# A change to a kernel

A Trainium2 kernel in raw Bass. Each change is traced through the code before it is run; then its result is given, and at the end why.

## The inputs

From the reference program:

~~~python
D_MODEL = 1024
BATCH = 1
SEQ = 1024
DEPTH = 1
DEC_BATCH = 1
DEC_SEQ = 32
PAST_LEN = 1024
CHUNK = 64
D_MIX = D_MODEL
D_RET = D_MIX // 2
H_RET = 4
DK_RET = D_RET // H_RET
DV_RET = DK_RET
D_CONV = D_MIX - D_RET
CONV_W = 3
D_IN = 4 * D_RET + 3 * D_CONV
ROPE_THETA = 10000.0
RMS_EPS = 1e-6
PEER_HEADS = 8
N_KEYS = 128
N_EXPERTS = N_KEYS * N_KEYS
PEER_TOPK = 16
D_KEY = 256
D_KEY_HALF = D_KEY // 2
PEER_BLOCK = 256
kernel_name = "hybrid_retention_shortconv_peer_stream_step"
_drawn_inputs = setup_inputs
def setup_inputs(seed: int = 0) -> dict:
    key = jax.random.key(seed)
    ks = jax.random.split(key, 16)
    nrm = jax.random.normal
    f32 = jnp.float32
    return {
        "x_prompt": nrm(ks[0], (BATCH, SEQ, D_MODEL), f32),
        "x_sample": nrm(ks[1], (DEC_BATCH, DEC_SEQ, D_MODEL), f32),
        "state_ret": nrm(ks[2], (DEPTH, DEC_BATCH, H_RET, DK_RET, DV_RET), f32),
        "state_conv": nrm(ks[3], (DEPTH, DEC_BATCH, CONV_W - 1, D_CONV), f32),
        "norm_mix_g": 1.0 + 0.02 * nrm(ks[4], (DEPTH, D_MODEL), f32),
        "w_in": nrm(ks[5], (DEPTH, D_MODEL, D_IN), f32) * D_MODEL ** -0.5,
        "conv_w": nrm(ks[6], (DEPTH, CONV_W, D_CONV), f32) * CONV_W ** -0.5,
        "w_out": nrm(ks[7], (DEPTH, D_MIX, D_MODEL), f32) * D_MIX ** -0.5,
        "norm_ffn_g": 1.0 + 0.02 * nrm(ks[8], (DEPTH, D_MODEL), f32),
        "peer_wq": nrm(ks[9], (DEPTH, D_MODEL, PEER_HEADS * D_KEY), f32) * D_MODEL ** -0.5,
        "peer_keys1": nrm(ks[10], (DEPTH, PEER_HEADS, N_KEYS, D_KEY_HALF), f32) * D_KEY_HALF ** -0.5,
        "peer_keys2": nrm(ks[11], (DEPTH, PEER_HEADS, N_KEYS, D_KEY_HALF), f32) * D_KEY_HALF ** -0.5,
        "peer_u": nrm(ks[12], (DEPTH, N_EXPERTS, D_MODEL), f32) * D_MODEL ** -0.5,
        "peer_v": nrm(ks[13], (DEPTH, N_EXPERTS, D_MODEL), f32) * PEER_HEADS ** -0.5,
        "norm_final_g": 1.0 + 0.02 * nrm(ks[14], (D_MODEL,), f32),
    }
def setup_inputs(seed=0):
    import zlib
    import numpy as np
    out = dict(_drawn_inputs(seed))
    spreads = {}
    factors = {'norm_ffn_g': 2.89, 'norm_final_g': 2.874}
    for name, (base, spread) in spreads.items():
        noise = np.random.default_rng([zlib.crc32(name.encode()), seed]).standard_normal(out[name].shape)
        drawn = base * np.exp(spread * noise) if base else spread * noise
        out[name] = __import__('jax').numpy.asarray(drawn.astype(out[name].dtype))
    for name, factor in factors.items():
        out[name] = (out[name] * factor).astype(out[name].dtype)
    return out
~~~

## The kernel

This version passes the check below. Parts that the changes do not touch are left out, as marked.

~~~python
from contextlib import ExitStack
import concourse.bass as bass
from concourse import mybir
F32 = mybir.dt.float32
I32 = mybir.dt.int32
U32 = mybir.dt.uint32
ALU = mybir.AluOpType
ACT = mybir.ActivationFunctionType
AX_X = mybir.AxisListType.X
P = 128
D = 1024
KC = D // P
SEQ = 1024
DEC = 32
TOK = SEQ + DEC
TILES = SEQ // P
SAMPLE = TILES
H = 4
RET = H * P
CH = (D - RET) // P
PH = 8
BLK = 2 * PH
NK = 128
TOPK = 16
STEPS = PH * TOPK
QUADS = P // DEC
TOTAL = TILES * STEPS + STEPS // QUADS
RING = 7
BUFFERS = 3
UNIT = 256
# ... lines 31 to 33 left out
LOWEST = -3.0e38
GROUPS = [(0, 1), (2, 3), (4, 5), (6, 7, SAMPLE)]
ORDERS = [(0, 1), (2, 3), (4, 5), (SAMPLE, 6, 7)]
RANK = {t: r for r, t in enumerate(t for order in ORDERS for t in order)}
FIRST = -2 * STEPS
# ... lines 39 to 49 left out
def width(j):
    return sum(rows_of(t) for t in GROUPS[j])
# ... lines 52 to 59 left out
def mix_at(t):
    j = group_of(t)
    if t == 1:
        return 4
    return conv_at(j) + (24 if j in (1, 2) else 4) + MIX_EVERY * place(t)
def out_at(t):
    j = group_of(t)
    return max(mix_at(t) + 22, conv_at(j) + USE_EVERY * CONV_UNITS + 2 + 10 * place(t))
def x_turn_at(t):
    if t < 2:
        return first_use_at(0) - 4 + 16 * t
    return first_use_at(group_of(t)) - 10 + 4 * place(t)
# ... lines 72 to 78 stand in the diff
def x_turn(t):
    return [x[1:] for x in TURNS].index((t, "x"))
def last_turn_at(j):
    return max(x[0] for x in TURNS if group_of(x[1]) == j and x[2] == "xn")
PASSES = [(0, 0, (0,), -130, 4, 0), (0, 1, (0,), -106, 4, 0), (0, 2, (0,), 12, 3, 1), (0, 3, (0,), 22, 2, 1)]
PASSES += [(0, h, (0, 1), 43 + 14 * (h - 4), 3, 0) for h in range(4, PH)]
PASSES += [(0, h, (1,), 96 + 7 * h, 3, 0) for h in range(4)]
for j in range(1, len(GROUPS)):
    PASSES += [(j, h, GROUPS[j], last_turn_at(j) + 5 + 15 * h, 2, 0) for h in range(PH)]
SCORES = [(h, t) for _, h, tiles, *_ in PASSES for t in tiles]
CHOICES = [c for c in SCORES if c[1] != SAMPLE] + [c for c in SCORES if c[1] == SAMPLE]
def score(h, t):
    return SCORES.index((h, t))
def pick(h, t):
    return CHOICES.index((h, t))
# ... lines 94 to 99 left out
def keys_at(h, t):
    n = pass_of(h, t)
    return copy_at(n) + 1 + (3 if t == SAMPLE else 7 * PASSES[n][2].index(t))
def scores_at(h, t):
    return keys_at(h, t) + (1 if PASSES[pass_of(h, t)][4] > 2 else 2)
def choose_at(h, t):
    if (h, t) == (1, 0):
        return 0
    return choose_at(PH - 1, t - 1) + 7 * (h + 1) if t == SAMPLE else scores_at(h, t) + 1
# ... lines 109 to 115 stand in the diff
    return sum(keys_at(h, t) < slot for h, t in SCORES)
def turns_before(slot):
    return sum(x[0] < slot for x in TURNS)
def uses_of(j):
    out = []
# ... lines 121 to 145 left out
def taken_all(j):
    flat = [x[0] for u in USES[:j + 1] for x in u]
    by_act = sum(k in ("ret", "C") for k in flat)
    return by_act, len(flat) - by_act
# ... lines 150 to 169 left out
def layer_kernel(nc, xT, x, w_ret, w_conv, w_out, wq, keysT, uv, g_mix, g_ffn, g_fin, conv_par,
                 ret_state, cos_sin, decay_p, decay_s, edge_p, edge_s, block_decay, ident, sel, iota,
                 y, out_ret_p, out_ret_s, out_conv_p, out_conv_s):
    with ExitStack() as ctx:
        def sb(name, shape, dt=F32):
            return ctx.enter_context(nc.sbuf_tensor(name, shape, dt))
        def sem(name):
            return ctx.enter_context(nc.semaphore(name))
        wide = max(width(j) for j in range(len(GROUPS)))
        ring = sb("ring", [P, RING, 2 * D])
        w_out_sb = sb("w_out_sb", [P, KC, D])
        keys_sb = sb("keys_sb", [P, BLK, NK])
# ... lines 182 to 184 left out
        conv_out = sb("conv_out", [P, CH, wide])
# ... lines 186 to 190 left out
        top_v = sb("top_v", [P, 2, TOPK])
        top_i = sb("top_i", [P, 2, TOPK], U32)
        top_f = sb("top_f", [P, 2, TOPK])
        best_v = sb("best_v", [P, TOPK])
        best_i = sb("best_i", [P, TOPK], U32)
        half_i = sb("half_i", [P, TOPK, 2], U32)
        half_f = sb("half_f", [P, TOPK, 2])
        pick_f = sb("pick_f", [P, TOPK])
        idx = sb("idx", [P, 4, STEPS], I32)
        gate = sb("gate", [P, 4, STEPS])
        reduced = sb("reduced", [P, 2, PH])
        x1 = sb("x1", [P, 2, D])
        xn = sb("xn", [P, 3, D])
        dots = sb("dots", [P, RING])
        weights = sb("weights", [P, RING])
        g_ffn_sb = sb("g_ffn_sb", [P, D])
        g_fin_sb = sb("g_fin_sb", [P, D])
        ident_sb = sb("ident_sb", [P, P])
        iota_sb = sb("iota_sb", [P, TOPK])
# ... lines 210 to 214 left out
        state_p = sb("state_p", [P, H, P])
        state_s = sb("state_s", [P, H, P])
        eps_sb = sb("eps_sb", [P, 1])
# ... lines 218 to 220 left out
        stat = sb("stat", [P, 10])
# ... lines 222 to 228 left out
        pairs = pairs_left[:, 0, :].rearrange("p (i j) -> p i j", i=TOPK)
        left = pairs_left[:, 1, :]
        hot = pairs_left[:, :, :].rearrange("p a b -> p (a b)")
        sum_T = [xn[:, t % 3, :].rearrange("p (k t) -> p k t", k=KC) for t in range(TILES + 1)]
        folded_T = xn[:, 0, 0:KC * DEC].rearrange("p (k t) -> p k t", k=KC)
# ... lines 234 to 245 left out
        def gatedT_of(t):
            return vg_of(t)[:, RET:].rearrange("p (h c) -> p h c", h=H)
        def x1_of(t):
            return x1[:, t % 2, :] if t < SAMPLE else xn_in[:, 0:D]
        def xn_of(t):
            return xn[:, t % 3, :] if t < SAMPLE else xn_in[:, D:2 * D]
# ... lines 252 to 263 left out
        expert_sum = ctx.enter_context(nc.psum_tensor("expert_sum", [P, D], F32))
        x1_ps = ctx.enter_context(nc.psum_tensor("x1_ps", [P, D], F32))
        tp = ctx.enter_context(nc.psum_tensor("tp", [P, 2, 512], F32))
        mm = ctx.enter_context(nc.psum_tensor("mm", [P, 2, 512], F32))
        def bank_of(j, q):
            b = bank_index(j, q)
            return expert_sum[:, (b - 1) * 512:b * 512] if b else mm[:, 1, :]
        def pass_width(n):
            return sum(rows_of(t) for t in PASSES[n][2])
        def query_bank(n, s):
            w = pass_width(n)
            return mm[:, PASSES[n][5], s * 2 * P:s * 2 * P + w] if w <= 2 * P else mm[:, s, 0:w]
        def queryT(n, s):
            w = pass_width(n)
            if w <= 2 * P:
                return qT[:, s * 2 * P:s * 2 * P + w]
            return conv_tmp[:, 0, 0:w] if s else qT[:, 0:w]
        def xnT_of_first():
            return qk_of(0).rearrange("p (k c) -> p k c", k=KC)
        def xnT_of_pass(n):
            j, h, tiles = PASSES[n][:3]
            if tiles == (0,):
                return xnT_of_first()
            at = column(tiles[0])
            return xnT_of_group(j)[:, :, at:at + pass_width(n)]
        consts_in, w_out_in, keys_in, par_in, g_mix_in = (sem("consts_in"), sem("w_out_in"), sem("keys_in"),
# ... lines 290 to 295 stand in the diff
        x_in = [sem("x_in0"), sem("x_in1"), sem("x_in2")]
        cs_in, cs_second_in = sem("cs_in"), sem("cs_second_in")
        state_in = sem("state_in")
        state_out = sem("state_out")
        tails_ready, tails_out = sem("tails_ready"), sem("tails_out")
        x_squared, x_scaled = sem("x_squared"), sem("x_scaled")
        projected, act_took, dve_took = sem("projected"), sem("act_took"), sem("dve_took")
        TAKEN = dict(act=act_took, dve=dve_took)
        silu_done, rotated, qkT_ready, qkT_copied = (sem("silu_done"), sem("rotated"), sem("qkT_ready"),
                                                     sem("qkT_copied"))
        scores_ready, decayed_ready, ret_ready = sem("scores_ready"), sem("decayed_ready"), sem("ret_ready")
        ret_squared, ret_rooted, gated = sem("ret_squared"), sem("ret_rooted"), sem("gated")
        gatedT_ready, gatedT_copied = sem("gatedT_ready"), sem("gatedT_copied")
        wout_done, x1_ready, x1_squared, xn_ready = (sem("wout_done"), sem("x1_ready"), sem("x1_squared"),
                                                     sem("xn_ready"))
        xnT_ready, xnT_copied = sem("xnT_ready"), sem("xnT_copied")
        queried, query_copied, keyed, keyed_copied = (sem("queried"), sem("query_copied"), sem("keyed"),
                                                      sem("keyed_copied"))
        scores_read, exp_in, exp_done, chosen, gate_ready = (sem("scores_read"), sem("exp_in"), sem("exp_done"),
                                                             sem("chosen"), sem("gate_ready"))
# ... lines 316 to 318 left out
        slot_free = sem("slot_free")
        dotted, gelu_done, weighed, scaled = sem("dotted"), sem("gelu_done"), sem("weighed"), sem("scaled")
        sum_started, sum_copied, folded, sum_back = (sem("sum_started"), sem("sum_copied"), sem("folded"),
                                                     sem("sum_back"))
        sum_squared, sum_stat, y_ready = sem("sum_squared"), sem("sum_stat"), sem("y_ready")
# ... lines 324 to 328 left out
        def wait(eng, s, value):
            if value > 0:
                eng.wait_ge(s, value)
# ... lines 332 to 335 left out
        def started(*generators):
            return [[g, FIRST - 1] for g in generators]
        def bc(ap, axis, n):
            ap = ap.unsqueeze(axis)
            shape = list(ap.shape)
            shape[axis] = n
            return ap.broadcast_to(shape)
# ... lines 343 to 353 left out
        def end_of(t):
            return min((t + 1) * STEPS, TOTAL)
# ... lines 356 to 361 left out
        def _(sp):
# ... lines 363 to 459 left out
            programs = started(load_first(), load_stream(), load_consts(),
# ... lines 461 to 467 left out
            for t in range(TILES - 2, TILES + 1):
                y_stored(sp, t)
        @block.gpsimd
        def _(pool):
            for g in range(TOTAL):
                t, k = tile_of(g)
# ... lines 474 to 480 stand in the diff
                else:
                    pool.wait_ge(projected, use_at(0, "ret", g, 1) + 1)
                rows = idx[:, 1 if t == SAMPLE else t % 4, k:k + 1]
                pool.indirect_dma_start(ring[:, g % RING, :], None, uv,
                                        bass.IndirectOffsetOnAxis(ap=rows, axis=0)).then_inc(landed[g % RING], 16)
        @block.scalar
        def _(act):
# ... lines 488 to 490 left out
            act.activation(stat[:, 8:9], eps_sb[:, :], ACT.Sqrt).then_inc(root_table, 1)
            def norm(t):
# ... lines 493 to 502 left out
                act.activation(vg_of(t)[0:n, :], x_of(t)[0:n, :], ACT.Square,
                               accum_out=stat[0:n, 8:9]).then_inc(x_squared, 1)
                act.wait_ge(x_squared, 2 * r + 1)
                act.activation(stat[0:n, 8:9], stat[0:n, 8:9], ACT.Sqrt, bias=eps_sb[0:n, :],
                               scale=1.0 / D).then_inc(x_squared, 1)
            def projection(j):
                for q, (kind, unit, t, slot) in enumerate(USES[j]):
                    if kind not in ("ret", "C"):
                        continue
                    yield slot if slot in range(4) else slot + 4
                    act.wait_ge(projected, USES_BEFORE[j] + q + 1)
                    bank = bank_of(j, q)
                    if kind == "C":
                        if unit:
                            act.wait_ge(dve_took, taken(j, q - 1)[1])
                        act.activation(gate_c[:, 0:width(j)], bank[:, 0:width(j)], ACT.Copy).then_inc(act_took, 1)
                        continue
                    n, at = rows_of(t), (unit % 4) * UNIT
                    if unit in (0, 4):
                        wait(act, x1_ready, GROUPS[j][0])
                        if t == SAMPLE:
                            act.wait_ge(sum_started, 5)
                            y_stored(act, 3)
                    dst = qk_of(t) if unit < 4 else vg_of(t)
                    act.activation(dst[0:n, at:at + UNIT], bank[0:n, 0:UNIT], ACT.Copy).then_inc(act_took, 1)
            def retention(t):
                n, r, j = rows_of(t), RANK[t], group_of(t)
                at = mix_at(t)
                yield at
                act.wait_ge(act_took, taken(j, use_at(j, "ret", RET_UNITS - 1, t))[1])
                g = vg_of(t)[0:n, RET:]
                act.activation(g, g, ACT.Silu).then_inc(silu_done, 1)
                yield at + 5
                for i in range(2):
                    act.wait_ge(qkT_ready, 2 * r + i + 1)
                    act.activation(qkT[:, i * H:(i + 1) * H, 0:n],
                                   tp[:, i, :].rearrange("p (h c) -> p h c", h=H)[:, :, 0:n],
                                   ACT.Copy).then_inc(qkT_copied, 1)
                yield at + 16
                act.wait_ge(ret_squared, r + 1)
                act.activation(stat[0:n, 0:H], stat[0:n, 0:H], ACT.Sqrt, bias=eps_sb[0:n, :],
                               scale=1.0 / P).then_inc(ret_rooted, 1)
                yield at + 20
                act.wait_ge(gatedT_ready, r + 1)
                act.activation(gatedT_of(t)[:, :, 0:n], mm[:, 0, :].rearrange("p (h c) -> p h c", h=H)[:, :, 0:n],
                               ACT.Copy).then_inc(gatedT_copied, 1)
            def out(t):
# ... lines 550 to 555 stand in the diff
                act.activation(xn_of(t)[0:n, :], x1_of(t)[0:n, :], ACT.Square,
                               accum_out=stat[0:n, 4:5]).then_inc(x1_squared, 1)
                act.wait_ge(x1_squared, 2 * r + 1)
                act.activation(stat[0:n, 4:5], stat[0:n, 4:5], ACT.Sqrt, bias=eps_sb[0:n, :],
                               scale=1.0 / D).then_inc(x1_squared, 1)
            def turn_round(c):
                slot, t, of = TURNS[c]
# ... lines 563 to 569 left out
                for i in range(2):
                    yield slot + 2 + i
                    act.wait_ge(xnT_ready, 2 * c + i + 1)
                    act.activation(dst[:, i * 4:(i + 1) * 4, :],
                                   tp[:, i, :].rearrange("p (h c) -> p h c", h=4)[:, :, 0:n],
                                   ACT.Copy).then_inc(xnT_copied, 1)
# ... lines 576 to 584 stand in the diff
                                       ACT.Copy).then_inc(query_copied, 1)
                    else:
                        for s in range(2):
# ... lines 588 to 598 stand in the diff
                for t, first, last in GATES:
                    n = rows_of(t)
                    yield choose_at(last, t) + 6
                    act.wait_ge(exp_in, pick(last, t) + 1)
                    g = gate[0:n, t % 4, first * TOPK:(last + 1) * TOPK]
                    act.activation(g, g, ACT.Exp).then_inc(exp_done, 1)
            def quads():
                yield QUADS_AT
                y_stored(act, 5)
                act.wait_ge(xn_ready, RANK[SAMPLE] + 1)
                for q in range(QUADS):
                    act.activation(xn[q * DEC:(q + 1) * DEC, 2, :], xn_of(SAMPLE)[0:DEC, :],
                                   ACT.Copy).then_inc(quads_xn, 1)
# ... lines 612 to 617 stand in the diff
                yield end_of(t) + 3
                act.wait_ge(sum_back, t + 1)
                act.activation(xn[0:n, t % 3, :], x1_ps[0:n, :], ACT.Square,
                               accum_out=stat[0:n, 6:7]).then_inc(sum_squared, 1)
                act.wait_ge(sum_squared, 2 * t + 1)
                act.activation(stat[0:n, 6:7], stat[0:n, 6:7], ACT.Sqrt, bias=eps_sb[0:n, :],
                               scale=1.0 / D).then_inc(sum_squared, 1)
            programs = started(*[finish(t) for t in range(TILES + 1)],
# ... lines 626 to 652 left out
        def _(pe):
# ... lines 654 to 662 left out
            def projection(j):
                xnj = xn_of_group(j)
                w = width(j)
                for q, (kind, unit, t, slot) in enumerate(USES[j]):
# ... lines 667 to 677 left out
                    if kind == "ret":
# ... lines 679 to 681 left out
                        for k in range(KC):
# ... lines 683 to 685 left out
                            ins = pe.matmul(bank[0:n, 0:UNIT], xnj[:, k, at:at + n], weight[:, k, :],
                                            start=(k == 0), stop=(k == KC - 1))
                    else:
                        if unit == 0:
                            pe.wait_ge(xnT_copied, 2 * x_turn(ORDERS[j][-1]) + 2)
                        if unit % 2 == 0:
                            item = item_in("conv", j, unit // 2).rearrange("p (u k n) -> p u k n", u=2, k=KC)
                        for k in range(KC):
                            yield slot + k // 3
                            ins = pe.matmul(bank[:, 0:w], item[:, unit % 2, k, :], xnj[:, k, :],
                                            start=(k == 0), stop=(k == KC - 1))
                    ins.then_inc(projected, 1)
            def retention(t):
                n, r, j = rows_of(t), RANK[t], group_of(t)
                at = mix_at(t)
# ... lines 701 to 707 stand in the diff
                    for h in range(H):
                        ins = pe.transpose(tp[:, i, h * P:h * P + n], rot[0:n, i * H + h, :], ident_sb[0:n, 0:n])
                    ins.then_inc(qkT_ready, 1)
                yield at + 6
                pe.wait_ge(qkT_copied, 2 * r + 2)
                wait(pe, query_copied, copies_before(at))
                for h in range(H):
                    ins = pe.matmul(mm[0:n, 0, h * P:h * P + n], qkT[:, H + h, 0:n], qkT[:, h, 0:n],
                                    start=True, stop=True)
                ins.then_inc(scores_ready, 1)
# ... lines 718 to 721 left out
                for h in range(H):
# ... lines 723 to 726 left out
                    ins = pe.matmul(tp[:, 1, h * P:(h + 1) * P], k_dec_of(t)[0:n, h, :], v, start=True, stop=True)
                ins.then_inc(ret_ready, 1)
                yield at + 18
                pe.wait_ge(gated, r + 1)
                for h in range(H):
                    ins = pe.transpose(mm[:, 0, h * P:h * P + n], ret_o[0:n, h, :], ident_sb[0:n, 0:n])
                ins.then_inc(gatedT_ready, 1)
            def out(t):
                n, r, j = rows_of(t), RANK[t], group_of(t)
                at = out_at(t)
# ... lines 737 to 744 stand in the diff
                        wait(pe, y_ready, y_before_out(j))
                    lhsT = gatedT_of(t)[:, k, 0:n] if k < H else conv_out[:, k - H, column(t):column(t) + n]
                    for i in range(2):
# ... lines 748 to 753 stand in the diff
                src = x_hat_of(t) if of == "x" else xn_of(t)
# ... lines 755 to 764 stand in the diff
                for i in range(2):
# ... lines 766 to 771 stand in the diff
                    ins.then_inc(xnT_ready, 1)
            def queries():
                for m, (j, h, tiles, slot, pace, _) in enumerate(PASSES):
                    yield slot
                    pe.wait_ge(xnT_copied, 2 * turns_before(slot))
                    if m == 0:
                        pe.wait_ge(keys_in, 16)
                    else:
                        pe.wait_ge(query_copied, copied(m - 1))
                    if j == 0:
                        by_act, by_dve = taken_at(slot)
                        pe.wait_ge(act_took, by_act)
                        pe.wait_ge(dve_took, by_dve)
                    if pass_width(m) > 2 * P:
                        by_act, by_dve = taken_all(j)
                        pe.wait_ge(act_took, by_act)
                        pe.wait_ge(dve_took, by_dve)
                    weight = item_in("wq", m, h).rearrange("p (b k n) -> p b k n", b=2, k=KC)
                    for s in range(2):
                        for k in range(KC):
                            yield slot + (KC * s + k) // pace
# ... lines 793 to 806 stand in the diff
                    for s in range(2):
# ... lines 808 to 829 stand in the diff
            for g in range(TOTAL):
                advance(programs, g)
                t, k = tile_of(g)
                if k == 0:
                    n = rows_of(t)
                    pe.wait_ge(xn_ready, RANK[t] + 1)
                    if t == 0:
                        by_act, by_dve = taken_at(0)
                        pe.wait_ge(act_took, by_act)
                        pe.wait_ge(dve_took, by_dve)
                    wait(pe, sum_copied, t)
                    for c in range(KC):
                        ins = pe.matmul(expert_sum[:, c * P:c * P + n], x1_of(t)[0:n, c * P:(c + 1) * P],
                                        ident_sb[0:n, 0:n], is_transpose=True, start=(c % 4 == 0), stop=False,
                                        skip_group_check=True)
                    ins.then_inc(sum_started, 1)
                pe.wait_ge(scaled, g + 1)
                for c in range(KC):
                    ins = pe.matmul(expert_sum[:, c * P:(c + 1) * P], ring[:, g % RING, D + c * P:D + (c + 1) * P],
                                    ident_sb[:, :], is_transpose=True, start=False, stop=(g + 1 == end_of(t)),
                                    skip_group_check=True)
                ins.then_inc(slot_free, 1)
            for slot in range(TOTAL, LAST + 1):
                advance(programs, slot)
        @block.vector
        def _(dve):
            done = [0]
            def op(ins):
                ins.then_inc(dve_op, 1)
                done[0] += 1
# ... lines 860 to 866 stand in the diff
                yield x_turn_at(t) - 1
                dve.wait_ge(x_squared, 2 * r + 2)
                op(dve.reciprocal(stat[0:n, 9:10], stat[0:n, 8:9]))
                settle()
                for i in range(2):
                    cols = slice(i * D // 2, (i + 1) * D // 2)
                    dve.tensor_scalar(x_hat_of(t)[0:n, cols], x_of(t)[0:n, cols], stat[0:n, 9:10], None,
                                      ALU.mult).then_inc(x_scaled, 1)
                for i in range(2):
# ... lines 876 to 878 left out
                    wait(dve, projected, USES_BEFORE[j])
# ... lines 880 to 931 left out
            def retention(t):
# ... lines 933 to 982 left out
                dve.tensor_reduce(stat[0:n, 0:H], sq, AX_X, ALU.add).then_inc(ret_squared, 1)
# ... lines 984 to 987 left out
                op(dve.tensor_tensor(o, o, bc(stat[0:n, 0:H], 2, P), ALU.mult))
                settle()
                dve.wait_ge(silu_done, r + 1)
                dve.tensor_tensor(o, o, vg_of(t)[0:n, RET:].rearrange("p (h c) -> p h c", h=H),
                                  ALU.mult).then_inc(gated, 1)
            def out(t):
# ... lines 994 to 1007 stand in the diff
                                         ALU.mult, ALU.mult).then_inc(xn_ready, 1)
            def best16(values, indices, s, rest, read=None):
                op(dve.max(values[:, 0:8], s))
                settle()
                op(dve.max_index(indices[:, 0:8], values[:, 0:8], s))
                ins = dve.match_replace(rest, values[:, 0:8], s, LOWEST)
                if read is None:
                    op(ins)
                    settle()
                else:
                    ins.then_inc(scores_read, 1)
                    dve.wait_ge(scores_read, read)
# ... lines 1020 to 1035 stand in the diff
                        op(dve.tensor_single_scalar(tf[:, 0, :], ti[:, 0, :], float(NK), ALU.mult))
                        op(dve.tensor_copy(tf[:, 1, :], ti[:, 1, :]))
                        settle()
                        yield at + 3
                        best16(bv, bi, pairs[0:n].rearrange("p i j -> p (i j)"), left[0:n])
                        settle()
                        yield at + 4
                        dve.tensor_tensor(gate[0:n, t % 4, h * TOPK:(h + 1) * TOPK], bv,
                                          bv[:, 0:1].broadcast_to([n, TOPK]), ALU.subtract).then_inc(exp_in, 1)
# ... lines 1045 to 1060 left out
            def gates():
                for b, (t, first, last) in enumerate(GATES):
                    n, heads = rows_of(t), last - first + 1
                    yield choose_at(last, t) + 8
                    dve.wait_ge(exp_done, b + 1)
                    g = gate[0:n, t % 4, first * TOPK:(last + 1) * TOPK].rearrange("p (h k) -> p h k", k=TOPK)
                    op(dve.tensor_reduce(reduced[0:n, 0, 0:heads], g, AX_X, ALU.add))
                    settle()
                    op(dve.reciprocal(reduced[0:n, 1, 0:heads], reduced[0:n, 0, 0:heads]))
                    settle()
                    dve.tensor_tensor(g, g, bc(reduced[0:n, 1, 0:heads], 2, TOPK), ALU.mult).then_inc(gate_ready, 1)
            def quads():
                yield QUADS_AT
                steps = STEPS // QUADS
                dve.wait_ge(chosen, PH * (TILES + 1))
                dve.wait_ge(gate_ready, len(GATES))
                for q in range(QUADS):
                    rows, cols = slice(q * DEC, (q + 1) * DEC), slice(q * steps, (q + 1) * steps)
                    dve.tensor_copy(idx[rows, 1, 0:steps], idx[0:DEC, SAMPLE % 4, cols]).then_inc(quads_idx, 1)
                    dve.tensor_copy(gate[rows, 1, 0:steps], gate[0:DEC, SAMPLE % 4, cols]).then_inc(quads_gate, 1)
            def finish(t):
# ... lines 1082 to 1091 stand in the diff
                dve.wait_ge(sum_stat, t + 1)
                if t == 0:
                    dve.wait_ge(g_fin_in, 16)
                dve.scalar_tensor_tensor(xn[0:n, t % 3, :], x1_ps[0:n, :], stat[0:n, 7:8], g_fin_sb[0:n, :],
                                         ALU.mult, ALU.mult).then_inc(y_ready, 1)
# ... lines 1097 to 1103 stand in the diff
                t, k = tile_of(g)
                if k == 0:
                    if t == SAMPLE:
                        dve.wait_ge(quads_xn, QUADS)
                    else:
                        dve.wait_ge(xn_ready, RANK[t] + 1)
# ... lines 1110 to 1117 left out
def constants():
    import numpy as np
    f = np.float32
    half = P // 2
# ... lines 1122 to 1126 left out
    scale = P ** -0.5
# ... lines 1128 to 1186 left out
~~~

## The check

Each version is built for the chip and then run in the instruction-level simulator with its race detector on. The run must end, and the outputs must be finite and agree with the reference within bounds. A version can fail by a data race, a semaphore race, a deadlock, NaN or inf, wrong values, a read of memory that it has not written, or a refusal by the build. The simulator fills memory that was never written with NaN and refuses most reads of bytes that still belong to an earlier tile. The race detector takes semaphore waits and drains, with what follows from them, as order. Queue order serves between TensorE's matmuls and transposes, except in the row-tile case below; on another engine it does not order a compute instruction's write after an earlier compute instruction's read, whatever the distance. It also counts as data races, when nothing orders them, two engines on one PSUM bank and 32-partition quadrant, reads included; two matmuls from different row tiles of one tiling mode into one bank and quadrant; and two Pool instructions in which different Q7 cores both read or both write the same 16 partitions, the cores being counted from each operand's start partition. A wait on an engine's compute instruction covers its earlier compute instructions. Most reads of SBUF or PSUM bytes last written under another tensor's name are refused, padding included.

## Change 1, to the kernel above

~~~diff
--- before.py
+++ after.py
@@ -72,7 +72,7 @@
 def residual_stays(t):
     return t < 2 or t in (2, 4)
 TURNS = [(x_turn_at(t), t, "x") for t in RANK]
-TURNS += [(out_at(0) + 14, 0, "first"), (mix_at(1) + 23, 0, "xn"), (out_at(1) + 13, 1, "xn")]
+TURNS += [(out_at(0) + 10, 0, "first"), (mix_at(1) + 23, 0, "xn"), (out_at(1) + 13, 1, "xn")]
 for j in range(1, len(GROUPS)):
     TURNS += [(out_at(ORDERS[j][-1]) + 12 + 3 * place(t), t, "xn") for t in ORDERS[j]]
 TURNS.sort()
@@ -109,7 +109,7 @@
 def passes_before(slot):
     return sum(p[3] < slot for p in PASSES)
 def copies_before(slot):
-    return sum(1 + (width(p[0]) > 2 * P) for p in PASSES if p[3] < slot)
+    return sum(1 + (n == 0 or width(p[0]) > 2 * P) for n, p in enumerate(PASSES) if p[3] < slot)
 def copied(n):
     return copies_before(PASSES[n][3] + 1)
 def scores_before(slot):
@@ -290,6 +290,10 @@
                                                           sem("par_in"), sem("g_mix_in"))
         ident_in, g_ffn_in, g_fin_in = sem("ident_in"), sem("g_ffn_in"), sem("g_fin_in")
         eps_set, root_table = sem("eps_set"), sem("root_table")
+        state_set, warmed = sem("state_set"), sem("warmed")
+        x1_half, first_squared, xn_half = sem("x1_half"), sem("first_squared"), sem("xn_half")
+        first_keyed, first_read, chosen_first = sem("first_keyed"), sem("first_read"), sem("chosen_first")
+        last_table = sem("last_table")
         x_ahead_in = [sem("x_ahead_in0"), sem("x_ahead_in1"), sem("x_ahead_in2")]
         ret_in = [sem(f"ret_in{u}") for u in range(RING)]
         stream_in = [sem(f"stream_in{b}") for b in range(BUFFERS)]
@@ -474,7 +478,9 @@
                 if t == SAMPLE:
                     if k == 0:
                         pool.wait_ge(quads_idx, QUADS)
-                elif k % TOPK == 0:
+                elif g == 0:
+                    pool.wait_ge(chosen_first, 1)
+                elif k % TOPK == (TOPK // 2 if t == 0 and k < TOPK else 0):
                     pool.wait_ge(chosen, pick(k // TOPK, t) + 1)
                 if g >= RING:
                     pool.wait_ge(slot_free, g - RING + 1)
@@ -550,6 +556,22 @@
                 n, r, j = rows_of(t), RANK[t], group_of(t)
                 at = out_at(t)
                 yield at + 10
+                if r == 0:
+                    half = D // 2
+                    act.wait_ge(x1_half, 1)
+                    act.activation(xn_of(t)[:, 0:half], x1_of(t)[:, 0:half], ACT.Square,
+                                   accum_out=stat[:, 6:7]).then_inc(first_squared, 1)
+                    act.wait_ge(first_squared, 1)
+                    act.activation(stat[:, 7:8], stat[:, 6:7], ACT.Identity, bias=eps_sb[:, :],
+                                   scale=1.0 / D).then_inc(first_squared, 1)
+                    act.wait_ge(x1_ready, 1)
+                    act.activation(xn_of(t)[:, half:], x1_of(t)[:, half:], ACT.Square,
+                                   accum_out=stat[:, 4:5]).then_inc(x1_squared, 1)
+                    act.wait_ge(x1_squared, 1)
+                    act.wait_ge(first_squared, 2)
+                    act.activation(stat[:, 4:5], stat[:, 4:5], ACT.Sqrt, bias=stat[:, 7:8],
+                                   scale=1.0 / D).then_inc(x1_squared, 1)
+                    return
                 act.wait_ge(x1_ready, r + 1)
                 if 3 <= t < SAMPLE:
                     y_stored(act, t - 3)
@@ -576,9 +598,15 @@
             def queries():
                 for m, (j, h, tiles, *_) in enumerate(PASSES):
                     yield copy_at(m)
+                    w = pass_width(m)
+                    if m == 0:
+                        for s in range(2):
+                            act.wait_ge(queried, s + 1)
+                            act.activation(queryT(m, s), query_bank(m, s), ACT.Copy).then_inc(query_copied, 1)
+                        continue
                     act.wait_ge(queried, 2 * (m + 1))
-                    wait(act, keyed, score(h, tiles[0]))
-                    w = pass_width(m)
+                    act.wait_ge(first_keyed, 2)
+                    wait(act, keyed, score(h, tiles[0]) - 1)
                     if w <= 2 * P:
                         act.activation(qT[:, :].rearrange("p (s c) -> p s c", s=2)[:, :, 0:w],
                                        mm[:, PASSES[m][5], :].rearrange("p (s c) -> p s c", s=2)[:, :, 0:w],
@@ -588,11 +616,13 @@
                             act.activation(queryT(m, s), query_bank(m, s), ACT.Copy).then_inc(query_copied, 1)
             def score_copies():
                 for c, (h, t) in enumerate(SCORES):
+                    if c == 0:
+                        continue
                     n = rows_of(t)
                     yield scores_at(h, t)
-                    act.wait_ge(keyed, c + 1)
+                    act.wait_ge(keyed, c)
                     if t < SAMPLE:
-                        wait(act, scores_read, pick(h, t))
+                        wait(act, scores_read, pick(h, t) - 1)
                     act.activation(scores_of(t, h)[0:n, :, :], tp[0:n, c % 2, 0:2 * NK].rearrange("p (s k) -> p s k", s=2),
                                    ACT.Copy).then_inc(keyed_copied, 1)
             def exponentials():
@@ -612,6 +642,17 @@
             def finish(t):
                 n = rows_of(t)
                 yield end_of(t)
+                if t == SAMPLE:
+                    act.activation(stat[:, 8:9], eps_sb[:, :], ACT.Sqrt).then_inc(last_table, 1)
+                    yield end_of(t) + 3
+                    act.wait_ge(last_table, 1)
+                    act.wait_ge(sum_back, t + 1)
+                    act.activation(xn[0:n, t % 3, :], x1_ps[0:n, :], ACT.Square,
+                                   accum_out=stat[0:n, 6:7]).then_inc(sum_squared, 1)
+                    act.wait_ge(sum_squared, 2 * t + 1)
+                    act.activation(stat[0:n, 6:7], stat[0:n, 6:7], ACT.Sqrt, bias=eps_sb[0:n, :],
+                                   scale=1.0 / D).then_inc(sum_squared, 1)
+                    return
                 act.wait_ge(slot_free, end_of(t))
                 act.activation(sum_T[t][:, :, :], expert_sum[:, :].rearrange("p (k t) -> p k t", k=KC),
                                ACT.Copy).then_inc(sum_copied, 1)
@@ -701,7 +742,7 @@
                 yield at + 3
                 if r == 0:
                     pe.wait_ge(consts_in, 16 * len(CONSTS))
-                wait(pe, keyed_copied, scores_before(at))
+                scores_left_tp(scores_before(at))
                 wait(pe, xnT_copied, 2 * turns_before(at))
                 pe.wait_ge(rotated, r + 1)
                 for i in range(2):
@@ -737,8 +778,6 @@
                 for k in range(KC):
                     yield at + k
                     if k == 0:
-                        if r == 0:
-                            pe.wait_ge(w_out_in, 16)
                         pe.wait_ge(gatedT_copied, r + 1)
                         pe.wait_ge(dve_took, taken_all(j)[1])
                         wait(pe, x1_ready, r)
@@ -748,6 +787,17 @@
                         ins = pe.matmul(x1_ps[0:n, i * 512:(i + 1) * 512], lhsT,
                                         w_out_sb[:, k, i * 512:(i + 1) * 512], start=(k == 0), stop=(k == KC - 1))
                 ins.then_inc(wout_done, 1)
+            def first_out():
+                yield out_at(0)
+                pe.wait_ge(w_out_in, 16)
+                pe.wait_ge(gatedT_copied, 1)
+                pe.wait_ge(dve_took, taken_all(0)[1])
+                for i in range(2):
+                    for k in range(KC):
+                        lhsT = gatedT_of(0)[:, k, :] if k < H else conv_out[:, k - H, 0:P]
+                        ins = pe.matmul(x1_ps[:, i * 512:(i + 1) * 512], lhsT,
+                                        w_out_sb[:, k, i * 512:(i + 1) * 512], start=(k == 0), stop=(k == KC - 1))
+                    ins.then_inc(wout_done, 1)
             def turn_round(c):
                 slot, t, of = TURNS[c]
                 n = rows_of(t)
@@ -755,10 +805,10 @@
                 yield slot
                 if c == 0:
                     pe.wait_ge(ident_in, 16)
-                if of != "x":
+                if of == "xn":
                     pe.wait_ge(xn_ready, RANK[t] + 1)
                 wait(pe, xnT_copied, 2 * c)
-                wait(pe, keyed_copied, scores_before(slot))
+                scores_left_tp(scores_before(slot))
                 retained = [r for t0, r in RANK.items() if mix_at(t0) + 15 <= slot]
                 if retained:
                     pe.wait_ge(ret_squared, max(retained) + 1)
@@ -766,6 +816,8 @@
                     yield slot + i
                     if of == "x":
                         pe.wait_ge(x_scaled, 2 * RANK[t] + i + 1)
+                    if of == "first":
+                        pe.wait_ge(xn_ready if i else xn_half, 1)
                     for k in range(4 * i, 4 * i + 4):
                         ins = pe.transpose(tp[:, i, k % 4 * P:k % 4 * P + n], src[0:n, k * P:(k + 1) * P],
                                            ident_sb[0:n, 0:n])
@@ -793,14 +845,24 @@
                             ins = pe.matmul(query_bank(m, s), weight[:, s, k, :], xnT_of_pass(m)[:, k, :],
                                             start=(k == 0), stop=(k == KC - 1))
                         ins.then_inc(queried, 1)
+            def scores_left_tp(n):
+                if n:
+                    pe.wait_ge(first_read, 2)
+                wait(pe, keyed_copied, n - 1)
             def scoring():
                 for c, (h, t) in enumerate(SCORES):
                     n, m = rows_of(t), pass_of(h, t)
                     yield keys_at(h, t)
+                    if c == 0:
+                        pe.wait_ge(xnT_copied, 2 * turns_before(keys_at(h, t)))
+                        for s in range(2):
+                            pe.wait_ge(query_copied, s + 1)
+                            pe.matmul(tp[:, s, 0:NK], queryT(m, s), keys_sb[:, s, :],
+                                      start=True, stop=True).then_inc(first_keyed, 1)
+                        continue
                     pe.wait_ge(query_copied, copied(m))
                     pe.wait_ge(xnT_copied, 2 * turns_before(keys_at(h, t)))
-                    if c >= 2:
-                        pe.wait_ge(keyed_copied, c - 1)
+                    scores_left_tp(max(c - 1, 1))
                     retained = [r for t0, r in RANK.items() if mix_at(t0) + 15 <= keys_at(h, t)]
                     pe.wait_ge(ret_squared, max(retained) + 1)
                     at = column(t) - column(PASSES[m][2][0])
@@ -808,22 +870,29 @@
                         ins = pe.matmul(tp[0:n, c % 2, s * NK:(s + 1) * NK], queryT(m, s)[:, at:at + n],
                                         keys_sb[:, 2 * h + s, :], start=True, stop=True)
                     ins.then_inc(keyed, 1)
+            def warm_up():
+                yield FIRST
+                pe.wait_ge(state_set, 1)
+                for i in range(6):
+                    ins = pe.matmul(tp[:, 1, :], state_p[:, 0, :], state_p[:, :, :].rearrange("p h c -> p (h c)"),
+                                    start=True, stop=True)
+                ins.then_inc(warmed, 1)
             def back(t):
                 n = rows_of(t)
                 yield end_of(t) + 1
-                pe.wait_ge(sum_copied, t + 1)
+                if t < SAMPLE:
+                    pe.wait_ge(sum_copied, t + 1)
                 pe.wait_ge(x1_ready, x1_before_back(t))
                 wait(pe, y_ready, t)
-                total_T = sum_T[t]
-                if t == SAMPLE:
-                    pe.wait_ge(folded, 1)
-                    total_T = folded_T
+                total_T = sum_T[t] if t < SAMPLE else folded_T
                 for c in range(KC):
+                    if t == SAMPLE and c % 4 == 0:
+                        pe.wait_ge(folded, c // 4 + 1)
                     ins = pe.transpose(x1_ps[0:n, c * P:(c + 1) * P], total_T[:, c, :], ident_sb[:, :])
                 ins.then_inc(sum_back, 1)
-            programs = started(*[back(t) for t in range(TILES + 1)],
-                               *[projection(j) for j in range(4)],
-                               *[stage(t) for t in RANK for stage in (retention, out)],
+            programs = started(warm_up(), *[back(t) for t in range(TILES + 1)],
+                               *[projection(j) for j in range(4)], *[retention(t) for t in RANK],
+                               first_out(), *[out(t) for t in RANK if t],
                                *[turn_round(c) for c in range(len(TURNS))], queries(), scoring())
             for slot in range(FIRST, 0):
                 advance(programs, slot)
@@ -860,7 +929,7 @@
             def settle():
                 dve.wait_ge(dve_op, done[0])
             dve.memset(eps_sb[:, :], EPS).then_inc(eps_set, 1)
-            op(dve.memset(state_p[:, :, :], 0.0))
+            dve.memset(state_p[:, :, :], 0.0).then_inc(state_set, 1)
             op(dve.memset(new_tail[:, :, 0, :], 0.0))
             def norm(t):
                 n, r, j, c = rows_of(t), RANK[t], group_of(t), x_turn(t)
@@ -994,14 +1063,29 @@
                 n, r, j = rows_of(t), RANK[t], group_of(t)
                 at = out_at(t)
                 yield at + 9
-                dve.wait_ge(wout_done, r + 1)
+                if r == 0:
+                    x1t = x1_of(t)
+                    for i in range(2):
+                        cols = slice(i * D // 2, (i + 1) * D // 2)
+                        dve.wait_ge(wout_done, i + 1)
+                        dve.tensor_tensor(x1t[:, cols], x1t[:, cols], x1_ps[:, cols],
+                                          ALU.add).then_inc(x1_ready if i else x1_half, 1)
+                    yield at + 11
+                    dve.wait_ge(x1_squared, 2)
+                    op(dve.reciprocal(stat[:, 5:6], stat[:, 4:5]))
+                    settle()
+                    dve.wait_ge(g_ffn_in, 16)
+                    for i in range(2):
+                        cols = slice(i * D // 2, (i + 1) * D // 2)
+                        dve.scalar_tensor_tensor(xn_of(t)[:, cols], x1t[:, cols], stat[:, 5:6], g_ffn_sb[:, cols],
+                                                 ALU.mult, ALU.mult).then_inc(xn_ready if i else xn_half, 1)
+                    return
+                dve.wait_ge(wout_done, r + 2)
                 dve.wait_ge(x_in[2 if t == SAMPLE else t % 2], 16 if t == SAMPLE else 16 * (t // 2 + 1))
                 x1t = x1_of(t)[0:n, :]
                 dve.tensor_tensor(x1t, x1t, x1_ps[0:n, :], ALU.add).then_inc(x1_ready, 1)
                 yield at + 11
                 dve.wait_ge(x1_squared, 2 * r + 2)
-                if r == 0:
-                    dve.wait_ge(g_ffn_in, 16)
                 op(dve.reciprocal(stat[0:n, 5:6], stat[0:n, 4:5]))
                 settle()
                 dve.scalar_tensor_tensor(xn_of(t)[0:n, :], x1t, stat[0:n, 5:6], g_ffn_sb[0:n, :],
@@ -1020,16 +1104,62 @@
                 op(dve.max(values[:, 8:16], rest))
                 settle()
                 op(dve.max_index(indices[:, 8:16], values[:, 8:16], rest))
+            def first_choice():
+                yield choose_at(0, 0)
+                for s in range(2):
+                    dve.wait_ge(first_keyed, s + 1)
+                    values, scored, rest = top_v[:, s, :], tp[:, s, 0:NK], left[:, s * NK:(s + 1) * NK]
+                    op(dve.max(values[:, 0:8], scored))
+                    settle()
+                    op(dve.max_index(top_i[:, s, 0:8], values[:, 0:8], scored))
+                    dve.match_replace(rest, values[:, 0:8], scored, LOWEST).then_inc(first_read, 1)
+                    dve.wait_ge(first_read, s + 1)
+                    op(dve.max(values[:, 8:16], rest))
+                    settle()
+                    op(dve.max_index(top_i[:, s, 8:16], values[:, 8:16], rest))
+                settle()
+                op(dve.tensor_tensor(pairs, bc(top_v[:, 0, :], 2, TOPK), bc(top_v[:, 1, :], 1, TOPK), ALU.add))
+                op(dve.tensor_single_scalar(top_f[:, 0, :], top_i[:, 0, :], float(NK), ALU.mult))
+                op(dve.tensor_copy(top_f[:, 1, :], top_i[:, 1, :]))
+                settle()
+                half = TOPK // 2
+                for e in range(2):
+                    part = slice(e * half, (e + 1) * half)
+                    source = left if e else pairs.rearrange("p i j -> p (i j)")
+                    work = pairs.rearrange("p i j -> p (i j)") if e else left
+                    if e:
+                        op(dve.match_replace(left, best_v[:, 0:8], pairs.rearrange("p i j -> p (i j)"), LOWEST))
+                        settle()
+                    op(dve.max(best_v[:, part], source))
+                    settle()
+                    op(dve.max_index(best_i[:, part], best_v[:, part], source))
+                    settle()
+                    op(dve.tensor_single_scalar(half_i[:, part, 0], best_i[:, part], 4, ALU.logical_shift_right))
+                    op(dve.tensor_single_scalar(half_i[:, part, 1], best_i[:, part], 15, ALU.bitwise_and))
+                    settle()
+                    op(dve.tensor_copy(half_f[:, part, :], half_i[:, part, :]))
+                    settle()
+                    op(dve.tensor_tensor(work.rearrange("p (a b) -> p a b", b=TOPK), bc(iota_sb[:, :], 1, 2 * half),
+                                         bc(half_f[:, part, :].rearrange("p k s -> p (k s)"), 2, TOPK), ALU.is_equal))
+                    settle()
+                    work4 = work.rearrange("p (k s b) -> p k s b", k=half, s=2)
+                    op(dve.tensor_tensor(work4, work4, bc(top_f[:, :, :], 1, half), ALU.mult))
+                    settle()
+                    op(dve.tensor_reduce(pick_f[:, part], work.rearrange("p (k b) -> p k b", k=half), AX_X, ALU.add))
+                    settle()
+                    dve.tensor_copy(idx[:, 0, part], pick_f[:, part]).then_inc(chosen if e else chosen_first, 1)
+                dve.tensor_tensor(gate[:, 0, 0:TOPK], best_v[:, :], best_v[:, 0:1].broadcast_to([P, TOPK]),
+                                  ALU.subtract).then_inc(exp_in, 1)
             def choices():
-                for h, t in CHOICES:
+                for h, t in CHOICES[1:]:
                         n, c, at = rows_of(t), score(h, t), choose_at(h, t)
                         tv, ti, tf, bv, bi = top_v[0:n], top_i[0:n], top_f[0:n], best_v[0:n], best_i[0:n]
                         for s in range(2):
                             yield at + s
                             if s == 0:
-                                dve.wait_ge(keyed_copied, c + 1)
+                                dve.wait_ge(keyed_copied, c)
                             best16(tv[:, s, :], ti[:, s, :], scores_of(t, h)[0:n, s, :], left[0:n, s * NK:(s + 1) * NK],
-                                   pick(h, t) + 1 if s and t < SAMPLE else None)
+                                   pick(h, t) if s and t < SAMPLE else None)
                         yield at + 2
                         settle()
                         op(dve.tensor_tensor(pairs[0:n], bc(tv[:, 0, :], 2, TOPK), bc(tv[:, 1, :], 1, TOPK), ALU.add))
@@ -1082,10 +1212,11 @@
                 n = rows_of(t)
                 if t == SAMPLE:
                     yield end_of(t) + 1
-                    dve.wait_ge(sum_copied, t + 1)
+                    dve.wait_ge(slot_free, end_of(t))
                     y_stored(dve, 6)
-                    sums = sum_T[t][:, :, :].rearrange("p k (q i) -> p k i q", q=QUADS)
-                    dve.tensor_reduce(folded_T[:, :, :], sums, AX_X, ALU.add).then_inc(folded, 1)
+                    for i in range(2):
+                        sums = expert_sum[:, i * 512:(i + 1) * 512].rearrange("p (k q i) -> p k i q", k=4, q=QUADS)
+                        dve.tensor_reduce(folded_T[:, i * 4:(i + 1) * 4, :], sums, AX_X, ALU.add).then_inc(folded, 1)
                 yield end_of(t) + 5
                 dve.wait_ge(sum_squared, 2 * t + 2)
                 dve.reciprocal(stat[0:n, 7:8], stat[0:n, 6:7]).then_inc(sum_stat, 1)
@@ -1097,7 +1228,7 @@
             programs = started(*[finish(t) for t in range(TILES + 1)],
                                *[norm(t) for t in RANK], *[conv(j) for j in range(4)],
                                *[stage(t) for t in RANK for stage in (retention, out)],
-                               choices(), gates(), quads())
+                               first_choice(), choices(), gates(), quads())
             for slot in range(FIRST, 0):
                 advance(programs, slot)
             for g in range(TOTAL):
~~~

### Trace

1. Hunks in order.
- TURNS: the "first" turn moves from `out_at(0) + 14` to `+ 10`.
- `copies_before`: pass 0 counts two copies.
- New semaphores: `state_set`, `warmed`, `x1_half`, `first_squared`, `xn_half`, `first_keyed`, `first_read`, `chosen_first`, `last_table`.
- Pool: gather 0 waits `chosen_first`; tile 0, head 0 waits `chosen` at k = 8.
- Act `out`, r = 0: square in halves, `stat[:, 6:7]`, `7:8`, `4:5`.
- Act `queries`: two copies for m = 0; new waits for later passes.
- Act `score_copies`: skips c = 0; counts lowered by one.
- Act `finish(SAMPLE)`: no sum copy; a Sqrt into `stat[:, 8:9]`.
- PE `retention`, `turn_round`, `scoring`: `scores_left_tp`.
- PE `first_out`: `x1_ps` in halves, two `wout_done` increments.
- PE `scoring`, c = 0: one matmul per `tp` bank.
- PE `warm_up`: six matmuls from `state_p` into `tp[:, 1, :]`, increments `warmed`.
- PE `back`: `folded` in two steps; the program list changes.
- DVE: the `state_p` memset increments `state_set` instead of `dve_op`.
- DVE `out`, r = 0 in halves; otherwise `wout_done` r + 2.
- DVE `first_choice`; `choices` drops entry 0; `finish(SAMPLE)` reduces from `expert_sum`.

2. Counts. `wout_done`: 2 from `first_out`, then 1 per tile, so rank r gives r + 2 (r = 1: 3, r = 8: 10), as DVE waits. `keyed`: score c raises it to c, Act waits c. `keyed_copied`: copy c gives c, DVE waits c. `scores_read`: CHOICES[0] = (0, 0) no longer increments, so pick p gives p; Act's copy for pick p waits p − 1, the previous read; for p = 1 it waits nothing, and nothing has read that buffer before. `query_copied`: `copied(0)` = 2, and each later value rises by one. All agree.

3. `warm_up`. The operands are fp32 `state_p[:, 0, :]` [128, 128] and [128, 512], output one bank: legal. `state_set` orders them after the memset. No printed line waits on `warmed`. Does anything touch `tp` bank 1 or `state_p` unordered? `warm_up` is first in the list at slot FIRST, ahead of every transpose. The Trainium skill (PSUM — Partial Sum Buffer) states that matmuls start and complete in program order, so Act's wait on `xnT_ready` covers them. DVE's later write of `state_p` is in lines left out. A DVE wait on `ret_ready`, a later PE instruction, would cover both the matmuls' read and, through `state_set`, the memset.

4. Tile 0 `out`. `x1_ps` is [128, 1024] fp32, two banks. DVE reads half 0 after `wout_done` ≥ 1 while PE writes half 1, another bank. The wait on `x_in` does not run for r = 0; `residual_stays(0)` is true, and whether `x1_of(0)` aliases `x_of(0)` is decided in lines left out. Act squares half 0 after `x1_half`, half 1 after `x1_ready`. Value: sqrt(s2/D + (s1/D + eps)), correct. DVE's write of `xn` follows `x1_squared` ≥ 2, which covers both Act squares. `stat[:, 6:8]` is reused by `finish(0)` after `sum_back`, which follows `xn_ready` through PE; the old read is covered.

5. "First" turn. PE waits `xn_half` for i = 0 (columns 0 to 511) and `xn_ready` for i = 1. Cycle? PE emits `first_out` at `out_at(0)`, DVE adds at +9, Act squares at +10, DVE scales at +11, Act copies at +12. PE's wait at +10 needs DVE's +11 work, which waits only on Act's +10 work and `g_ffn_in`. Instructions emitted on DVE between +9 and +11 by `conv` are left out; the printed ones form no cycle.

6. Score 0. `keys_at(0, 0)` lies after slot −130. PE writes `tp[:, 0, 0:128]` after `query_copied` ≥ 1 and `tp[:, 1, 0:128]` after ≥ 2. DVE reads bank 0 after `first_keyed` ≥ 1 while PE writes bank 1: different banks. The dropped `ret_squared` wait: `query_copied` follows `queried`, after the "first" turn, which waited `ret_squared` for tile 0. Score 1: `scores_left_tp(max(0, 1))` waits `first_read` ≥ 2 before writing bank 1; the `match_replace` that increments is the last DVE reader of that bank and covers `max` and `max_index`. Score 2: n = 1, `first_read`, bank 0. Score 3: n = 2, `keyed_copied` ≥ 1, the copy of score 1. The old wait c − 1 counted copy 0, so c − 2 is the same copy. Act's pass 1 copy into `qT` waits `first_keyed` ≥ 2, closing the write after PE's read.

7. `first_choice`, legality. `max`, `max_index` and `match_replace` read fp32 PSUM with one PSUM input each; outputs are SBUF. The Trainium skill (PSUM — Partial Sum Buffer) permits VectorE reads and one PSUM tensor input. Any stricter builder rule for these instructions is not printed.

8. `first_choice`, hazards. `pairs` and `left` are 256 wide (two slices of NK). The writes of `rest` touch disjoint halves. e = 0: source `pairs`, `work` = `left`; the `is_equal` write of `left` follows several `settle()` calls after the last `max_index` on `rest`. Shapes: [128, 16, 16] both sides, `half_f[:, part, :]` merges to 16 contiguous elements; `work4` is [8, 2, 16] against `top_f` broadcast; the reduce over 32 gives i·128 + j. The copy `idx[:, 0, 0:8]` increments `chosen_first` and reads `pick_f[:, 0:8]`. e = 1: `match_replace` writes `left`, last read by the reduce, which was settled. It then overwrites `pairs` after the `max_index` on `left` is settled; `pairs` was last read by the settled `match_replace`. `pick_f[:, 8:16]` is disjoint from the unsettled read.

9. After `first_choice`. The last `gate` op reads `best_v` and increments `exp_in`, without `settle`. Does the next write of `best_v` race? Choice (1, 0) writes it in `best16` at slot 3, after several `settle()` calls on later DVE ops; a wait on an engine's compute instruction covers its earlier compute instructions, so both that read and the `pick_f` reads are closed. `exp_in` and `chosen` each get one increment for pick 0, keeping pick + 1.

10. Pool. g = 0 waits `chosen_first` for columns 0 to 7; g = 8 waits `chosen` ≥ pick(0, 0) + 1 = 1 for columns 8 to 15; g = 16 has k % 16 == 0 and waits pick(1, 0) + 1 = 2. For t ≥ 1, k = 0 keeps the old rule. DVE emits choice (1, 0) from slot 0, before step 16.

11. Sample finish. TOTAL = 1024 + 32 = 1056. DVE waits `slot_free` ≥ 1056, then reads `expert_sum` bank 0 and bank 1: k = 4, q = 4, i = 32 gives 512, output [128, 4, 32]. It writes `folded_T` in `xn[:, 0]` after `y_stored(dve, 6)`. PE reads chunks 0 to 3 after `folded` ≥ 1, chunks 4 to 7 after ≥ 2. Act writes `xn[0:32, 2]` (8 % 3) after `sum_back` ≥ 9, which follows all dots. The start of the sample sum waits `sum_copied` ≥ 8, still reached.

12. The table-warming Sqrt writes `stat[:, 8:9]` with no wait of its own. Last readers: DVE's norm reciprocal and Act's norm Sqrt. Act has since waited `xnT_ready` counts past every "x" turn, which follow `x_scaled`, which follows `settle()` on the reciprocal and `x_squared`. Ordered. `eps_sb` was read by Act from the start.

13. Weighing. No printed line gives a fault: counts agree, and each moved access has a wait. The riskiest new access is DVE reading `tp` directly beside later PE writes, closed by `pe.wait_ge(first_read, 2)` in `scores_left_tp`. Next come the unwaited `warmed` and `state_p`, closed by PE order on the printed lines, and the dropped `x_in` wait for tile 0, whose lines are left out. A data race there remains the likeliest failure, but the forecast is a pass.

Verdict before the run: it passes the check (chance of passing: 66 in 100).

### Result

The version failed with a data race.

~~~text
PsumBankConflict: PSUM bank conflict (core 0): Activation READ(mm) and the earlier PE WRITE(mm) both use PSUM bank 6, partitions 0-31, and nothing orders them: the earlier instruction is PE instruction #258 and engine Activation is only synchronized with PE instructions through #250.
Prior Instruction I-12256 :  PE Matmult out=[dt.float32@mm_set+256:[[1024, 128], [1, 128]]] in=[dt.float32@qkvg_set+896:[[4096, 128], [1, 128]], dt.float32@stream_set+3968:[[6144, 128], [1, 128]]] start_tensor_calc=False stop_tensor_calc=True tile_size=(128, 128) tile_position=(0, 0)  update:S[queried]++1
Current Instruction I-4674 : ACT Activation wait:S[queried]>=1 out=[dt.float32@qT_set:[[512, 128], [1, 128]]] in=[dt.float32@mm_set:[[1024, 128], [1, 128]], 0, 1, 0] func=ActivationFunctionType.Copy  update:S[query_copied]++1
~~~

## Trying a fix

The message sets Activation's copy of `mm` columns from 0, waiting `queried` >= 1, against PE instruction #258, a matmul into `mm` from column 256. Activation is synchronized with PE only through #250, eight instructions (`KC`) earlier. `PASSES[0]` covers one tile, so `pass_width(0)` is 128 and `query_bank(0, s)` takes the branch `mm[:, PASSES[n][5], s * 2 * P:...]`: both halves lie in bank 0 of `mm`. The added `act.wait_ge(queried, s + 1)` starts the first copy while PE still writes the second half there. A repair must order both halves' matmuls before the first read. A second bank would also serve, but `mm[:, 1, :]` belongs to `bank_of`. The other split pairs, in `x1_ps` and `tp`, use one bank per half.

~~~diff
--- before.py
+++ after.py
@@ -601,6 +601,6 @@
                     w = pass_width(m)
                     if m == 0:
+                        act.wait_ge(queried, 2)
                         for s in range(2):
-                            act.wait_ge(queried, s + 1)
                             act.activation(queryT(m, s), query_bank(m, s), ACT.Copy).then_inc(query_copied, 1)
                         continue
~~~

After `queried` >= 2 PE has finished both halves, and the next printed writers of that bank wait for `query_copied`, now 2 for pass 0. The two copies remain, so counts are unchanged. The earlier kernel waited for the same value at the same slot, so no new deadlock is expected. The remaining risk is a second fault hidden by the first, in the direct reads of `tp` or at left-out waits on the renumbered semaphores. Chance of passing: 77 in 100.

The patched version passed the check.

The run shows that ordering both halves' matmuls before Act's first read of their shared bank is enough for the check; the patch was not run on a chip. "A repair must order both halves' matmuls before the first read" is too strict: holding PE's second half until the first copy is done would order the two accesses as well. The patch cures the fault. It gives up one overlap: the first copy no longer runs beside the second half's matmuls. The reason against another bank, "`mm[:, 1, :]` belongs to `bank_of`", is too strong: `query_bank` itself puts passes 2 and 3 there, since the last field of their `PASSES` entries is 1. Whether that bank is free during pass 0 depends on left-out lines. A half in another free bank would keep the overlap.

## Why change 1 failed

The deciding rule comes from the check and the Trainium skill (PSUM — Partial Sum Buffer): two engines may not touch one bank and quadrant unordered, even at disjoint columns. Before the change, `act.wait_ge(queried, 2 * (m + 1))` held the copy of pass 0 until both halves were done.

A chip would be harmed whenever the two overlap: the same page reports `PSUM_COLLISION`, status 1004 and mostly wrong read data (not run on a chip).

The trace in hindsight. No step visited the source of Act's new copies. Step 1 listed "two copies for m = 0" without naming the bank, step 2 only counted `query_copied`, and step 6 began downstream: "PE writes `tp[:, 0, 0:128]` after `query_copied` ≥ 1". The bank question was asked for the split reads of `x1_ps` and `tp`, but not for `mm`, although `query_bank` is printed.

Step 13's "No printed line gives a fault" is therefore false, and "each moved access has a wait" missed that this wait was too low. Step 2's "nothing has read that buffer before" was asserted with `scores_of` unprinted. The lines behind the suspicions about `warmed` and `x_in` stand unchanged in the patched version, and the check raised nothing there; that is a simulator pass only.

To carry over. When one wait before a PSUM access is split so that one engine starts on the first part while another still reads or writes the second, evaluate the address helper for each part and confirm that they lie in different banks or quadrants; disjoint columns of one bank are not enough.
